# A change to a kernel

A Trainium2 kernel in raw Bass. Each change is traced through the code before it is run; then its result is given, and at the end why.

## The inputs

From the reference program:

~~~python
D_MODEL = 1024
BATCH = 1
SEQ = 128
DEPTH = 1
DEC_BATCH = 1
DEC_SEQ = 2048
PAST_LEN = 128
GRID_W = 64
D_MIX = D_MODEL
D_ATT = D_MIX // 2
D_CONV = D_MIX - D_ATT
HEAD_DIM = 64
V_DIM = 2 * HEAD_DIM
N_ATT_HEADS = D_ATT // V_DIM
CONV_W = 3
ROPE_FREQS = HEAD_DIM // 4
ROPE_BASE = 10000.0
Q_BLOCK = 128
EPS = 1e-6
SPLITS = (D_ATT, D_ATT, D_ATT, D_ATT, D_CONV, D_CONV, D_CONV, D_CONV)
D_IN = sum(SPLITS)
kernel_name = "hymba_diffattn_shortconv_dit_step"
_drawn_inputs = setup_inputs
def setup_inputs(seed: int = 0) -> dict:
    key = jax.random.key(seed)
    ks = jax.random.split(key, 20)
    f = jnp.float32
    nrm = lambda k, s, sc: jax.random.normal(k, s, f) * sc
    return {
        "x_prompt": nrm(ks[0], (BATCH, SEQ, D_MODEL), 1.0),
        "x_sample": nrm(ks[1], (DEC_BATCH, DEC_SEQ, D_MODEL), 1.0),
        "cache_k": nrm(ks[2], (DEC_BATCH, DEPTH, PAST_LEN, N_ATT_HEADS, 2, HEAD_DIM), 1.0),
        "cache_v": nrm(ks[3], (DEC_BATCH, DEPTH, PAST_LEN, N_ATT_HEADS, V_DIM), 1.0),
        "c": nrm(ks[4], (DEC_BATCH, D_MODEL), 1.0),
        "c_ctx": nrm(ks[5], (D_MODEL,), 1.0),
        "norm_w": 1.0 + nrm(ks[6], (DEPTH, D_MODEL), 0.02),
        "w_ada": nrm(ks[7], (DEPTH, D_MODEL, 3 * D_MODEL), 0.5 * D_MODEL ** -0.5),
        "b_ada": nrm(ks[8], (DEPTH, 3 * D_MODEL), 0.02),
        "w_in": nrm(ks[9], (DEPTH, D_MODEL, D_IN), D_MODEL ** -0.5),
        "q_norm_w": 1.0 + nrm(ks[10], (DEPTH, HEAD_DIM), 0.02),
        "k_norm_w": 1.0 + nrm(ks[11], (DEPTH, HEAD_DIM), 0.02),
        "lambda_q1": nrm(ks[12], (DEPTH, HEAD_DIM), 0.1),
        "lambda_k1": nrm(ks[13], (DEPTH, HEAD_DIM), 0.1),
        "lambda_q2": nrm(ks[14], (DEPTH, HEAD_DIM), 0.1),
        "lambda_k2": nrm(ks[15], (DEPTH, HEAD_DIM), 0.1),
        "subln_w": 1.0 + nrm(ks[16], (DEPTH, V_DIM), 0.02),
        "conv_w": nrm(ks[17], (DEPTH, CONV_W, D_CONV), CONV_W ** -0.5),
        "conv_b": nrm(ks[18], (DEPTH, D_CONV), 0.02),
        "w_out": nrm(ks[19], (DEPTH, D_MIX, D_MODEL), D_MIX ** -0.5),
    }
def setup_inputs(seed=0):
    import zlib
    import numpy as np
    out = dict(_drawn_inputs(seed))
    spreads = {}
    factors = {'cache_k': 8.0,
     'cache_v': 8.0,
     'norm_w': 2.843,
     'q_norm_w': 8.0,
     'k_norm_w': 2.739,
     'lambda_q1': 8.0,
     'lambda_k1': 4.597,
     'lambda_q2': 64.0,
     'lambda_k2': 8.0,
     'subln_w': 64.0,
     'conv_b': 26.682}
    for name, (base, spread) in spreads.items():
        noise = np.random.default_rng([zlib.crc32(name.encode()), seed]).standard_normal(out[name].shape)
        drawn = base * np.exp(spread * noise) if base else spread * noise
        out[name] = __import__('jax').numpy.asarray(drawn.astype(out[name].dtype))
    for name, factor in factors.items():
        out[name] = (out[name] * factor).astype(out[name].dtype)
    return out
~~~

## The kernel

This version passes the check below. Parts that the changes do not touch are left out, as marked.

~~~python
import math
from contextlib import ExitStack
import numpy as np
import concourse.bass as bass
from concourse import mybir
F32 = mybir.dt.float32
F32R = mybir.dt.float32r
ALU = mybir.AluOpType
ACT = mybir.ActivationFunctionType
AX = mybir.AxisListType
P = 128
D = 1024
DJ = D // P
SAMPLE, PROMPT, CACHE = 2048, 128, 128
T = SAMPLE + PROMPT
KEYS = SAMPLE + CACHE
KCOLS = KEYS + PROMPT
H = 4
HD = 64
N = 512
NG = -(-T // N)
GW = -(-T // (NG * 64)) * 64
GROUPS = [(g * GW, min(GW, T - g * GW)) for g in range(NG)]
# ... lines 24 to 27 left out
XN = len(XGROUPS)
KT = KEYS // P
# ... lines 30 to 33 left out
QK_UNITS = 2 * NG
CV = 5
CV_UNITS = CV * NG
QT = SAMPLE // P
NORM_AT = {2: 0, 4: 1, 5: 2, 6: 3}
ITS = H * QT // 4
TGROUPS = [(0, 4), (4, 4), (8, 4), (12, 4), (16, 1)]
PIECES = [(0, 1024), (1024, SAMPLE), (SAMPLE, KEYS)]
# ... lines 42 to 48 stand in the diff
    if isinstance(value, int) and value <= 0:
        return
    eng.wait_ge(sem, value)
def hymba_layer(nc, a):
# ... lines 53 to 57 left out
    with ctx:
        def sb(name, shape, dt=F32, c=ctx):
            return c.enter_context(nc.sbuf_tensor(name, shape, dt))
        def sem(name):
            return ctx.enter_context(nc.semaphore(name))
        ps = ctx.enter_context(nc.psum_tensor("ps", [P, 8, N], F32))
        cst = sb("cst", [P, 3, P])
        ident, ones, blk = cst[:, 0], cst[:, 1], cst[:, 2]
# ... lines 66 to 71 left out
        xss = sb("xss", [P, XN, 2])
# ... lines 73 to 85 left out
        cb = sb("cb", [P, D])
        cw = sb("cw", [P, 4])
        with ExitStack() as actx:
# ... lines 89 to 92 left out
                craw = sb("craw", [P, H * P], F32, mctx)
            hT = sb("hT", [P, 2, DJ, T], F32R, actx)
# ... lines 95 to 100 stand in the diff
        with ExitStack() as bctx:
            kb = sb("kb", [P, 2, 2, KEYS], F32R, bctx)
            qb = sb("qb", [P, 4, 2, 2, P], F32R, bctx)
            e1 = sb("e1", [P, 2, KEYS], F32, bctx)
            e0 = sb("e0", [P, 4, KEYS], F32, bctx)
# ... lines 106 to 123 left out
        with ExitStack() as cctx:
            atr = sb("atr", [P, H, N], F32, cctx)
            csr = sb("csr", [P, 4, N], F32, cctx)
            sb("pad0", [P, 2 * KEYS - 8 * N], F32, cctx)
            mixc0 = sb("mixc0", [P, 2, H, N], F32R, cctx)
# ... lines 129 to 135 stand in the diff
            sb("pad4", [P, 2 * KEYS - 8 * N], F32, cctx)
            xr0 = sb("xr0", [P, DJ, N], F32, cctx)
            sb("pad5", [P, 2 * KEYS - 8 * N], F32, cctx)
# ... lines 139 to 147 stand in the diff
        vhi, vlo = scr[:, 6656:7168], scr[:, 7168:7680]
        vout = [vhi, vlo]
        cosT, sinT = scr[:, 0:T], scr[:, T:2 * T]
        qsq, qhi, qlo = ([scr[:, 2 * T + (2 * i + b) * N:2 * T + (2 * i + b + 1) * N] for b in range(2)] for i in range(3))
        qrs, qzn, qt1, qt2 = ([qx[:, 2 * i + b] for b in range(2)] for i in range(4))
        sig = scr[:, 0:2 * N].rearrange("p (b n) -> p b n", b=2)
        gs, ccs, cc_, chi, clo = (scr[:, i * N:(i + 1) * N] for i in range(2, 7))
        ub = scr[:, 7 * N:7 * N + SAMPLE + 2]
        up = scr[:, 7 * N + SAMPLE + 2:7 * N + SAMPLE + 2 + PROMPT + 2]
        g0 = 7 * N + SAMPLE + PROMPT + 4
        gcb = scr[:, g0:g0 + T]
        def useq(tg):
            c0, n = GROUPS[tg]
            return [(ub, c0, slice(0, n))] if tg < TG else [(ub, c0, slice(0, SPLIT)), (up, 0, slice(SPLIT, n))]
        def behind(tg):
            return (GROUPS[tg][0] - 1 if tg else 0), (T if tg == TG else GROUPS[tg][0] + GROUPS[tg][1] - 1)
# ... lines 164 to 170 left out
        s_gate = [sem(f"s_gate{i}") for i in range(2)]
        sc_zero = sem("sc_zero")
        sel_ready = sem("sel_ready")
        g_sig = sem("g_sig")
        g_done = sem("g_done")
        s_xt = sem("s_xt")
        dg_ready = sem("dg_ready")
        s_raw = [sem(f"s_raw{i}") for i in range(2)]
        mod_cp = sem("mod_cp")
        mod_tr = sem("mod_tr")
        s_raw2 = [sem(f"s_raw2{i}") for i in range(2)]
# ... lines 182 to 192 left out
        sq_ready = sem("sq_ready")
# ... lines 194 to 201 left out
        w_lo = sem("w_lo")
        z_mm = sem("z_mm")
        z_used = sem("z_used")
# ... lines 205 to 208 left out
        sh_ready = sem("sh_ready")
        p_t1 = sem("p_t1")
# ... lines 211 to 251 left out
        c_at = sem("c_at")
        c_ga = sem("c_ga")
# ... lines 254 to 259 stand in the diff
        c_y1 = sem("c_y1")
        c_y2 = sem("c_y2")
# ... lines 262 to 267 left out
        V_UNITS = TILES
        QK0 = V_UNITS
        CV0 = V_UNITS + H * QK_UNITS
# ... lines 271 to 277 stand in the diff
        def r32(ap):
            return ap.bitcast(F32R)
        def v_tiles(g):
            return range(max(0, 2 * g - 3), 2 * g - 1) if g < XN else range(2 * g - 3, TILES)
        def trbank(g):
            cnt = TGROUPS[g][1]
            return ps[:, 5 + g % 2, 0:cnt * P] if g < 4 else ps[:, 4, 2 * P:(2 + cnt) * P]
        @block.sync
        def _(sp):
            def load_w(c, buf):
                sp.dma_start(raw[:, buf], a["w_in"][c]).then_inc(s_raw[buf], 16)
# ... lines 289 to 291 left out
            def load_ada(hf):
                sp.dma_start(wad[:, hf], a["w_ada"][4 * hf:4 * hf + 4].rearrange("n p j c -> p n j c"))\
# ... lines 294 to 300 stand in the diff
            load_xt(0)
            load_ada(0)
# ... lines 303 to 306 left out
            load_w(0, 0)
            load_w(1, 1)
# ... lines 309 to 317 stand in the diff
                sp.dma_start(spill["k"][:, hl, :, T:KCOLS].rearrange("h p t -> p h t"),
                             src.rearrange("p (h t) -> p h t", h=H)).then_inc(stored, 16)
# ... lines 320 to 337 stand in the diff
                    sp.wait_ge(hlo_ready, XN)
                    sp.dma_start(scr[:, 0:2 * T], a["rope"]).then_inc(s_rope, 16)
                for t in v_tiles(g):
                    sp.wait_ge(z_used, t + 1)
# ... lines 342 to 344 left out
            for h in range(H):
                for u in range(QK_UNITS):
                    c0, n = GROUPS[u % NG]
# ... lines 348 to 356 stand in the diff
                    sp.wait_ge(q_lo, QK_UNITS * h + u + 1)
                    dst = spill["k"] if u < NG else spill["q"]
                    for hl, src in ((0, qhi), (1, qlo)):
                        sp.dma_start(dst[h, hl, :, c0:c0 + n], src[u % 2][:, 0:n]).then_inc(q_stored[u % 2], 16)
# ... lines 361 to 367 left out
            def load_k(head):
                for hl in range(2):
                    for k0, k1, c0 in ((0, SAMPLE, 0), (SAMPLE, KEYS, T)):
# ... lines 371 to 389 left out
            def load_prompt_v():
# ... lines 391 to 404 stand in the diff
                for hl, src in ((0, chi), (1, clo)):
                    sp.dma_start(spill["cv"][f, hl, :, c0:c1], src[:, 0:c1 - c0]).then_inc(stored, 16)
# ... lines 407 to 410 left out
            for f in range(H):
                c = CVC + CV * f
# ... lines 413 to 431 stand in the diff
                        load_w(c + 6, 1)
                    if tg == TG and f + 1 < H:
                        sp.wait_ge(w_lo, c + 6)
                        load_w(c + 7, 0)
                    if not (f == H - 1 and tg == TG):
                        store_conv(f, tg)
                    if f == H - 1 and tg < TG:
                        if tg == 0:
                            sp.wait_ge(stored, 32 + 32 * NG * f)
                            for i in range(2):
                                sp.wait_ge(v_stored[i], 16 * ((TILES + 1 - i) // 2))
                                sp.wait_ge(q_stored[i], 32 * H * QK_UNITS // 2)
                        sp.wait_ge(z_mm, CV0 + CV_UNITS * f + CV * (tg + 1))
# ... lines 445 to 451 stand in the diff
            first_keys(GROUPS[TG][0], SAMPLE, GROUPS[TG][0], s_k)
            first_keys(SAMPLE, KEYS, T, s_k)
# ... lines 454 to 460 left out
            def load_wo(n):
                wait(sp, c_wlo, n - 1)
                sp.dma_start(worw[:, n % 2], a["w_out"][n]).then_inc(c_raw[n % 2], 16)
            def load_att(tg):
                c0, n = GROUPS[tg]
                wait(sp, c_lo, 4 * tg)
# ... lines 467 to 470 left out
                sp.dma_start(atr[:, :, 0:n], spill["att"][:, :, c0:c0 + n].rearrange("h p t -> p h t")).then_inc(c_at, 16)
# ... lines 472 to 474 left out
            def load_mix(tg):
                c0, n = GROUPS[tg]
                par = tg % 2
                wait(sp, o_mm, DJ * (tg - 1))
# ... lines 479 to 481 left out
            def load_x(tg):
                c0, n = GROUPS[tg]
                par = tg % 2
                wait(sp, o_used, DJ * (tg - 1))
# ... lines 486 to 527 left out
        def _(pool):
            pool.memset(sc[:], 0.0).then_inc(sc_zero, 1)
            pool.memset(eps[:], EPS).then_inc(zr_ready, 1)
            pool.memset(lamc[:, 0:1], 1.0).then_inc(p_t1, 1)
            pool.wait_ge(s_rope, 16)
            def qk_unit(h, u, unit=True, lo=True):
                k = QK_UNITS * h + u
                b = u % 2
                if unit:
                    n = GROUPS[u % NG][1]
                    t1, t2 = qt1[b][:, 0:n], qt2[b][:, 0:n]
                    cols = slice(GROUPS[u % NG][0], GROUPS[u % NG][0] + n)
                    if u == NG + 1:
                        pool.wait_ge(aux_stored, 16 * (h + 2))
                    pool.wait_ge(z_used, QK0 + k + 1)
                    wait(pool, q_hi, k - 1)
                    wait(pool, q_lo, k - 1)
                    pool.tensor_tensor(t1, qzn[b][:, 0:n], cosT[:, cols], ALU.mult).then_inc(p_t1, 1)
                    pool.wait_ge(sh_ready, k + 1)
                    pool.tensor_tensor(t2, t2, sinT[:, cols], ALU.mult).then_inc(p_t2, 1)
                    pool.wait_ge(p_t1, 1 + k + 1)
                    pool.wait_ge(p_t2, k + 1)
                    pool.tensor_tensor(t1, t1, t2, ALU.add).then_inc(zr_ready, 1)
                if lo:
                    n = GROUPS[(u - 1) % NG][1]
                    pool.wait_ge(q_hi, k)
                    if u > 2 or not isinstance(h, int) or h > 0:
                        pool.wait_ge(q_stored[1 - b], 32 * (5 * h + (u - 3) // 2 + 1))
                    pool.tensor_tensor(r32(qlo[1 - b][:, 0:n]), qt1[1 - b][:, 0:n], qhi[1 - b][:, 0:n], ALU.subtract)\
                        .then_inc(q_lo, 1)
# ... lines 558 to 593 left out
        def _(pe):
            def spread(g):
                pe.wait_ge(dg_ready, g + 1)
                wait(pe, xn_ready, g - 1)
# ... lines 598 to 600 left out
            def passes(out, slot_of, rhs_of, parts=None, ready=0, factors=None):
                todo = [(0, 0), (0, 1), (1, 0)]
                for i, (l, r) in enumerate(todo):
                    if parts and i in (0, 2):
                        pe.wait_ge(parts[i // 2], ready)
                    if parts and ready == 1 and i < 2:
                        pe.wait_ge((w_hi, w_lo)[i], 4)
# ... lines 608 to 612 left out
                mm.then_inc(z_mm, 1)
# ... lines 614 to 626 left out
            for hf in range(4):
                pe.wait_ge(s_wada[hf], 16)
                columns(ps[:, hf, :], lambda j: wad[:, hf, :, j, :]).then_inc(mod_mm, 1)
# ... lines 630 to 634 left out
            for g in range(XN):
                for t in range(2 * g, min(2 * g + 2, TILES)):
                    wait(pe, z_used, t - 4)
# ... lines 638 to 644 left out
            def qk_sums(k, u):
                n = GROUPS[u % NG][1]
                pe.wait_ge(sq_ready, XN + k + 1)
                wait(pe, std_ready, XN + k - 1)
                pe.matmul(ps[:, 5 + (XN + u) % 2, 0:n], blk, qsq[u % 2][:, 0:n], start=True, stop=True)\
                    .then_inc(sum_mm, 1)
            def qk_unit(h, u, last=True):
                c0, n = GROUPS[u % NG]
                k = QK_UNITS * h + u
                if u % NG == 0:
                    pe.wait_ge(w_lo, QKC + 2 * h + u // NG + 1)
                pe.wait_ge(z_used, QK0 + k - 4)
                passes(ps[:, (QK0 + u) % BANKS, 0:n], lambda l, j: w[:, 4 if u < NG else 0, l, j, :],
                       lambda r, j: hT[:, r, j, c0:c0 + n])
                if last:
                    qk_sums(k - 1, (u - 1) % QK_UNITS)
# ... lines 661 to 666 left out
            with pe.Fori(0, H) as f:
                for tg in range(NG):
                    c0, n = GROUPS[tg]
                    for s in range(CV):
                        if tg == 0:
                            pe.wait_ge(w_lo, CVC + CV * f + s + 1)
                        pe.wait_ge(z_used, CV0 + CV_UNITS * f + CV * tg + s - 4)
# ... lines 674 to 694 left out
            def transposes(n, t, g):
# ... lines 696 to 702 left out
                if g == 1:
                    wait(pe, t_dve, n)
                else:
                    wait(pe, t_act, {0: 4 * n - 1, 2: 4 * n + 1, 3: 4 * n + 2, 4: 4 * n}[g])
# ... lines 707 to 725 left out
            def step(it, t, sc=True, tr=True, tr_last=True, pv=True):
                n = 4 * it + t
                for p in range(4):
                    if sc:
# ... lines 730 to 737 left out
                        wait(pe, exp_done, 4 * n + p - 1)
# ... lines 739 to 744 left out
                    if pv:
                        half = t % 2
                        b = t // 2
                        if p == 1 - half:
                            pe.wait_ge(s_v[half], (32 if half else 16) * ((it + 3) // 4))
                            if half == 0:
                                pe.wait_ge(t_act, 4 * (n - 3) + 3)
                                wait(pe, att_evac, 2 * it - (2 if t == 0 else 1))
# ... lines 753 to 758 left out
                    if sc and p == 1:
                        wait(pe, expc_done, n)
                        wait(pe, t_act, 4 * (n - S_TR))
                        scores(it, t, ps[:, 4, 0:P], 0, SAMPLE, KEYS)
                        scores(it, t, ps[:, 4, P:2 * P], 1, SAMPLE, KEYS).then_inc(s_ctx, 1)
            pe.wait_ge(z_used, ALL)
# ... lines 765 to 775 left out
                        prompt_product()
            with pe.Fori(2, ITS) as it:
# ... lines 778 to 784 stand in the diff
                else:
                    bank = 6 + k % 2
                    if k == H:
                        pe.wait_ge(t_dve, NT)
                    elif k == H + 1:
# ... lines 790 to 796 stand in the diff
                if half == 0:
                    if tg == 0:
# ... lines 799 to 832 left out
        def _(act):
# ... lines 834 to 838 left out
            def w_split(c, buf, slot, ordinal):
                act.wait_ge(s_raw[buf], 16 * ordinal)
                act.activation(w[:, slot, 0], raw[:, buf], ACT.Copy).then_inc(w_hi, 1)
            def v_hi(t):
                act.wait_ge(z_mm, t + 1)
                if t < 2:
                    act.wait_ge(stored, 32)
                else:
                    act.wait_ge(v_stored[t % 2], 16 * (t // 2))
                act.activation(vout[t % 2], ps[:, t % BANKS, :], ACT.Copy).then_inc(z_used, 1)
# ... lines 849 to 855 stand in the diff
                act.activation(modr[:, hf * N:(hf + 1) * N], ps[:, hf, :], ACT.Copy).then_inc(mod_cp, 1)
            def x_root(g):
                m = XGROUPS[g][1] // P
                act.wait_ge(sq_ready, g + 1)
                act.activation(xsd[:, g, 0:m], xss[:, g, 0:m], ACT.Sqrt, scale=1.0 / D, bias=eps[:]).then_inc(std_ready, 1)
# ... lines 861 to 873 left out
            for g in range(XN):
# ... lines 875 to 889 left out
                if 1 <= g < XN - 2:
                    x_square(g + 2)
# ... lines 892 to 898 stand in the diff
            for i in range(2):
                act.wait_ge(v_stored[i], 16 * ((TILES + 1 - i) // 2))
            act.wait_ge(aux_stored, 16)
            def qk_unit(h, u, sq=True, root=True, hi=True):
                k = QK_UNITS * h + u
                b = u % 2
                if sq:
                    n = GROUPS[u % NG][1]
                    act.wait_ge(z_mm, QK0 + k + 1)
                    act.wait_ge(sum_mm, XN + k - 1)
                    act.activation(qsq[b][:, 0:n], ps[:, (QK0 + u) % BANKS, 0:n], ACT.Square).then_inc(sq_ready, 1)
                if root:
                    n = GROUPS[(u - 1) % NG][1]
                    act.wait_ge(sum_mm, XN + k)
                    act.wait_ge(z_used, QK0 + k - 2)
                    act.activation(qrs[1 - b][:, 0:n], ps[:, 5 + (XN + u - 1) % 2, 0:n], ACT.Sqrt,
                                   scale=1.0 / HD, bias=eps[:]).then_inc(std_ready, 1)
                if u == 1 and sq:
                    act.wait_ge(z_mm, QK0 + QK_UNITS * h)
                    w_split(QKC + 2 * h + 1, 1, 0, 2 + h)
                if u == 6:
                    act.wait_ge(z_mm, QK0 + QK_UNITS * h + NG)
                    w_split(QKC + 2 * h + 2, 0, 4, 3 + h)
                if hi:
                    n = GROUPS[(u - 2) % NG][1]
                    act.wait_ge(zr_ready, 1 + k - 1)
                    if u > 3 or not isinstance(h, int) or h > 0:
                        act.wait_ge(q_stored[b], 32 * (5 * h + (u - 4) // 2 + 1))
# ... lines 927 to 941 stand in the diff
                    n = GROUPS[tg][1]
                    for s in range(2):
# ... lines 944 to 955 stand in the diff
                    w_split(0, 1, CV_SLOT[1], 8 + 2 * f)
# ... lines 957 to 961 left out
            def prompt_hi():
                act.wait_ge(pr_mm, 2)
                act.activation(atp[:].rearrange("p h t -> p (h t)"), ps[:, 7, :], ACT.Copy).then_inc(pr_a, 1)
            def prompt_out():
                act.wait_ge(pr_mm, 3)
                act.activation(pro[:], ps[:, 7, :], ACT.Copy).then_inc(pr_a, 1)
# ... lines 968 to 973 left out
            def tr_act(n, t, g):
                j0, cnt = TGROUPS[g]
                act.wait_ge(t_mm, 5 * n + g + 1)
                if g == 0 and t % 2 == 0:
                    wait(act, pv_mm, n - 2)
                act.activation(at[:, t // 2, j0:j0 + cnt, (t % 2) * P:(t % 2 + 1) * P],
                               trbank(g).rearrange("p (j q) -> p j q", j=cnt), ACT.Copy).then_inc(t_act, 1)
            def att_out(it, t):
                pb = 1 if t == 0 else 0
                act.wait_ge(pv_mm, 4 * it + t - S_PV)
                wait(act, att_stored[pb], 16 * (it - (2 if t == 0 else 1)))
                act.activation(atto[:, pb], ps[:, 7, pb * 2 * P:(pb + 1) * 2 * P], ACT.Copy).then_inc(att_evac, 1)
# ... lines 986 to 999 left out
            def step(it, t, sc=True, tr=True, tr_last=True, out=True, scale=True, after=False):
                n = 4 * it + t
                b = t % 2
                for p in range(4):
# ... lines 1004 to 1006 left out
                    if sc and p == 3:
                        act.wait_ge(mxc_done, n + 1)
                        wait(act, a1_ready, n - 1)
                        for mc in range(2):
                            dst = e0[:, t] if mc == 0 else e1[:, b]
                            em = act.activation(dst[:, SAMPLE:KEYS], ps[:, 4, mc * P:(mc + 1) * P], ACT.Exp,
                                                bias=stt[:, b, 0, 3 * mc + 2:3 * mc + 3],
                                                accum_out=stt[:, b, 1, 3 * mc + 2:3 * mc + 3])
                        em.then_inc(expc_done, 1)
                    if sc:
                        act.wait_ge(mx_done, 4 * n + p + 1)
                        if p == 0:
                            wait(act, t_mm, 5 * (n - 3))
                        if p == 2:
                            wait(act, a_ready, n - 1)
                        dst = e0[:, t] if m == 0 else e1[:, b]
                        act.activation(dst[:, c * 1024:(c + 1) * 1024],
                                       ps[:, 2 * c:2 * c + 2, :].rearrange("p c n -> p (c n)"), ACT.Exp,
                                       bias=stt[:, b, 0, 3 * m + c:3 * m + c + 1],
                                       accum_out=stt[:, b, 1, 3 * m + c:3 * m + c + 1]).then_inc(exp_done, 1)
# ... lines 1027 to 1032 left out
                    if tr and p < 3:
                        tr_act(n - S_TR, (t - S_TR) % 4, p)
# ... lines 1035 to 1040 stand in the diff
                        fm = act.activation(stt[:, b, 3, 3 * m:3 * m + 3], stt[:, b, 0, 3 * m:3 * m + 3], ACT.Exp,
                                            scale=-1.0, bias=stt[:, b, 5, 2 + m:3 + m])
                    fm.then_inc(f_done, 1)
            def square(tg, h):
                n = GROUPS[tg][1]
                k = H * tg + h
                if h == 0:
# ... lines 1048 to 1053 stand in the diff
                act.wait_ge(c_sum, k + 1)
                bank = k if tg == 0 else 6 + k % 2
                act.activation(csr[:, k % 4, 0:n], ps[:, bank, 0:n], ACT.Sqrt, scale=1.0 / P, bias=eps[:])\
                    .then_inc(c_std, 1)
            def mix_hi(tg, h):
                n = GROUPS[tg][1]
                k = H * tg + h
                act.wait_ge(c_y2, k + 1)
                wait(act, o_mm, DJ * (tg - 1))
                act.activation(mixa[tg % 2][:, 0, h, 0:n], cy[:, k % 2, 0:n], ACT.Copy).then_inc(c_hi, 1)
            for it in range(4):
                for t in range(4):
                    n = 4 * it + t
                    step(it, t, tr=n >= S_TR, tr_last=n > S_TR, out=n >= S_OUT and t % 2 == 0, scale=n >= 1)
# ... lines 1068 to 1074 stand in the diff
                    if WO0 <= n < WO0 + DJ:
                        wo_hi(n - WO0)
            with act.Fori(4, ITS) as it:
# ... lines 1078 to 1094 left out
        def _(dve):
# ... lines 1096 to 1105 left out
            dve.tensor_tensor(lamt[:, 4:5], lamt[:, 3:4], lamt[:, 2:3], ALU.subtract).then_inc(lam_ch, 1)
            dve.wait_ge(lam_ch, 6)
            dve.tensor_scalar(lamc[:, 1:2], lamt[:, 4:5], -LAM_INIT, None, ALU.add).then_inc(lam_ch, 1)
            def cache_lo(i):
                dve.wait_ge(hi_ready, i + 1)
                dve.tensor_tensor(r32(vlo), craw[:], vhi, ALU.subtract).then_inc(lo_ready, 1)
            cache_lo(0)
            def w_split(c, buf, slot, src=raw):
                dve.wait_ge(w_hi, c + 1)
                dve.tensor_tensor(w[:, slot, 1], src[:, buf], f32(w[:, slot, 0]), ALU.subtract).then_inc(w_lo, 1)
            def x_recip(g):
# ... lines 1117 to 1120 left out
                wait(dve, sum_mm, g - 1)
# ... lines 1122 to 1144 left out
            for c in range(2, 4):
                w_split(c, c % 2, c, raw2)
            for g in range(XN):
# ... lines 1148 to 1152 left out
                dve.tensor_tensor(hT[:, 1, :, c0:c0 + n], x, f32(hT[:, 0, :, c0:c0 + n]), ALU.subtract)\
                    .then_inc(hlo_ready, 1)
                if g < 2:
                    x_recip(g + 1)
                if g + 1 < XN:
# ... lines 1158 to 1164 stand in the diff
                n = GROUPS[u % NG][1]
                comp = 1 - u // NG
                k = QK_UNITS * h + u
                b = u % 2
                rs, zn = qrs[b][:, 0:n], qzn[b][:, 0:n]
                dve.wait_ge(std_ready, XN + k + 1)
                dve.reciprocal(rs, rs).then_inc(rstd_ready, 1)
                dve.wait_ge(rstd_ready, XN + k + 1)
                wait(dve, p_t1, k)
                wait(dve, sh_ready, k - 1)
                dve.scalar_tensor_tensor(zn, ps[:, (QK0 + u) % BANKS, 0:n], qks[:, comp:comp + 1], rs,
                                         ALU.mult, ALU.mult).then_inc(z_used, 1)
                wait(dve, zr_ready, k)
                dve.wait_ge(z_used, QK0 + k + 1)
                dve.tensor_copy(tick[:], eps[:])
                dve.stream_shuffle(qt2[b][:, 0:n], zn, [i ^ 16 for i in range(32)]).then_inc(sh_ready, 1)
                if u == 1:
                    w_split(QKC + 2 * h + 1, 1, 0)
                if u == 6:
# ... lines 1184 to 1193 stand in the diff
            for i, z in enumerate((ub[:, 0:1], ub[:, SAMPLE + 1:SAMPLE + 2], up[:, 0:1], up[:, PROMPT + 1:PROMPT + 2])):
                dve.memset(z, 0.0).then_inc(cvc, 1)
# ... lines 1196 to 1217 left out
            def conv_lo(f, tg):
# ... lines 1219 to 1221 left out
                dve.tensor_tensor(r32(clo[:, 0:c1 - c0]), cc_[:, 0:c1 - c0], chi[:, 0:c1 - c0], ALU.subtract)\
                    .then_inc(cvc, 1)
            def conv_group(f, tg):
                for i in range(3):
                    conv_tap(f, tg, i)
                conv_gate(f, tg)
# ... lines 1228 to 1250 stand in the diff
                    z0 = CV0 + CV_UNITS * f + CV * tg
                    z = [ps[:, (CV0 + s) % BANKS, 0:n] for s in range(CV)]
                    dve.wait_ge(sig_ready, 2 * (NG * f + tg) + 1)
                    dve.wait_ge(aux_stored, 16 * (1 + H) + 16 * (NG * f + tg))
                    dve.tensor_tensor(gs[:, 0:n], z[0], sig[:, 0, 0:n], ALU.mult).then_inc(z_used, 1)
                    dve.wait_ge(sig_ready, 2 * (NG * f + tg) + 2)
                    g = gcb[:, c0:c0 + n]
                    dve.tensor_tensor(g, z[1], sig[:, 1, 0:n], ALU.mult).then_inc(z_used, 1)
                    dve.wait_ge(z_mm, z0 + 3)
                    dve.wait_ge(z_used, z0 + 2)
                    dve.tensor_tensor(g, z[2], g, ALU.mult).then_inc(z_used, 1)
                    if tg == TG and not last:
                        w_split(CVC + CV * f + CV, 0, CV_SLOT[0])
                    dve.wait_ge(z_mm, z0 + 4)
                    dve.tensor_copy(ccs[:, 0:n], z[3]).then_inc(z_used, 1)
                    dve.wait_ge(z_mm, z0 + 5)
                    dve.wait_ge(z_used, z0 + 4)
# ... lines 1268 to 1270 left out
                    um.then_inc(z_used, 1)
                    if tg == TG and not last:
                        w_split(CVC + CV * f + CV + 1, 1, CV_SLOT[1])
                    dve.wait_ge(z_used, z0 + 5)
                    if tg == 0:
# ... lines 1276 to 1284 stand in the diff
                                          ALU.add).then_inc(mod_ch, 1)
            for f in range(H):
# ... lines 1287 to 1290 left out
            scores_p = maps(ps[:, 5:7, :].rearrange("p c n -> p (c n)"))
# ... lines 1292 to 1297 left out
            def prompt_shift():
                dve.wait_ge(pr_v, 1)
                dve.tensor_tensor(maps(ep[:]), scores_p, wide(stp[:, 0]), ALU.subtract).then_inc(pr_v, 1)
# ... lines 1301 to 1320 left out
            def wo_lo(n):
                dve.wait_ge(c_whi, n + 1)
                dve.tensor_tensor(wo[:, n, 1], worw[:, n % 2], f32(wo[:, n, 0]), ALU.subtract).then_inc(c_wlo, 1)
            def tr_dve(n, t):
                j0, cnt = TGROUPS[3]
                dve.wait_ge(t_mm, 5 * n + 4)
                if t % 2 == 0:
                    wait(dve, pv_mm, n - 2)
# ... lines 1329 to 1339 left out
            def step(it, t, sc=True, den=True, comb=True, tr_last=True):
                n = 4 * it + t
                b = t % 2
                for p in range(4):
                    m, c = p // 2, p % 2
                    if sc:
                        dve.wait_ge(s_pair, 4 * n + p + 1)
                        if p == 0:
                            wait(dve, coef_done, n - 1)
# ... lines 1349 to 1378 left out
                    if sc and p == 2:
                        dve.wait_ge(s_ctx, n + 1)
                        dve.tensor_reduce(stt[:, b, 0, 2:6:3], ps[:, 4, 0:2 * P].rearrange("p (m k) -> p m k", m=2), AX.X,
                                          ALU.max, negate=True).then_inc(mxc_done, 1)
                    if p == 1 and isinstance(n, int) and WO0 < n <= WO0 + DJ:
                        wo_lo(n - WO0 - 1)
                    if p == 2 and comb:
# ... lines 1386 to 1391 stand in the diff
                rs, y = csr[:, k % 4, 0:n], cy[:, k % 2, 0:n]
# ... lines 1393 to 1397 left out
                dve.scalar_tensor_tensor(y, atr[:, h, 0:n], sublns[:], rs, ALU.mult, ALU.mult).then_inc(c_y1, 1)
# ... lines 1399 to 1408 left out
            def mix_lo(tg, h):
# ... lines 1410 to 1412 left out
                dve.tensor_tensor(mixa[tg % 2][:, 1, h, 0:n], cy[:, k % 2, 0:n], f32(mixa[tg % 2][:, 0, h, 0:n]),
                                  ALU.subtract).then_inc(c_lo, 1)
# ... lines 1415 to 1430 left out
            for tg in range(NG):
                c0, n = GROUPS[tg]
                for o in range(DJ):
# ... lines 1434 to 1437 left out
                    wait(dve, o_st[o % 4], 16 * (2 * tg + o // 4))
                    for v, cols in ((0, slice(0, n)),) if tg < TG else ((0, slice(0, SPLIT)), (1, slice(SPLIT, n))):
                        ym = dve.scalar_tensor_tensor(yo[:, o % 4, cols], ps[:, k % 4, cols], mod[:, 16 + o, v:v + 1],
# ... lines 1441 to 1446 stand in the diff
                            mix_lo(tg + 1, H - 1)
def _rope_tables():
# ... lines 1449 to 1517 left out
~~~

## The check

Each version is built for the chip and then run in the instruction-level simulator with its race detector on. The run must end, and the outputs must be finite and agree with the reference within bounds. A version can fail by a data race, a semaphore race, a deadlock, NaN or inf, wrong values, a read of memory that it has not written, or a refusal by the build. The simulator fills memory that was never written with NaN and refuses most reads of bytes that still belong to an earlier tile.

## Change 1, to the kernel above

~~~diff
--- before.py
+++ after.py
@@ -42,7 +42,7 @@
 PARTS = [(1, 1024, 1536), (1, 1536, SAMPLE), (2, SAMPLE, KEYS)]
 S_COMB, S_TR, S_PV, S_OUT = 1, 2, 4, 6
 GATE_ROWS = [(v, o) for v in range(2) for o in range(-1, DJ)]
-GATE_CUT = [0, 5, 9, 14, 18]
+GATE_CUT = [0, 6, 12, 18, 18]
 NT = H * QT
 WO0 = 5
 def wait(eng, sem, value):
@@ -95,6 +95,7 @@
             with ExitStack() as qctx:
                 sb("pad2", [P, 2, 2, DJ, P], F32, qctx)
                 qx = sb("qx", [P, 8, N], F32, qctx)
+                xt1 = sb("xt1", [P, 2, D], F32, qctx)
             w = sb("w", [P, 5, 2, DJ, P], F32R, actx)
             raw = sb("raw", [P, 2, DJ, P], F32, actx)
             scr = sb("scr", [P, 8000], F32, actx)
@@ -129,7 +130,8 @@
             gar = sb("gar", [P, H, N], F32, cctx)
             sb("pad1", [P, 2 * KEYS + 16 * P - 12 * N], F32, cctx)
             cy = sb("cy", [P, 2, N], F32, cctx)
-            sb("pad2a", [P, KEYS - 2 * N], F32, cctx)
+            csh = sb("csh", [P, 2, N], F32R, cctx)
+            sb("pad2a", [P, KEYS - 4 * N], F32, cctx)
             yo = sb("yo", [P, 4, N], F32, cctx)
             sb("pad3", [P, KEYS - 4 * N], F32, cctx)
             mixa0 = sb("mixa0", [P, 2, H, N], F32R, cctx)
@@ -139,9 +141,11 @@
             mixc1 = sb("mixc1", [P, 2, H, N], F32R, cctx)
             mixa1 = sb("mixa1", [P, 2, H, N], F32R, cctx)
             xr1 = sb("xr1", [P, DJ, N], F32, cctx)
+            csl = sb("csl", [P, 2, N], F32R, cctx)
+            onesr = sb("onesr", [P, P], F32R, cctx)
         mixc, mixa, xr = (mixc0, mixc1), (mixa0, mixa1), (xr0, xr1)
         xs = scr[:, 0:4096].rearrange("p (b j t) -> p b j t", b=2, j=DJ)
-        xt = scr[:, 4096:6144].rearrange("p (i d) -> p i d", i=2)
+        xt = [scr[:, 4096:6144].rearrange("p (i d) -> p i d", i=2), xt1]
         dg = scr[:, 6144:6656].rearrange("p (b i t) -> p b i t", b=2, i=2)
         def xbuf(g):
             return xs[:, g % 2, :, 0:XGROUPS[g][1]]
@@ -254,6 +258,9 @@
         c_mix = [sem(f"c_mix{i}") for i in range(2)]
         c_x = [sem(f"c_x{i}") for i in range(2)]
         c_sq = sem("c_sq")
+        c_sqh = sem("c_sqh")
+        c_sql = sem("c_sql")
+        c_one = sem("c_one")
         c_sum = sem("c_sum")
         c_std = sem("c_std")
         c_rs = sem("c_rs")
@@ -271,7 +278,7 @@
         ALL = CV0 + H * CV_UNITS
         CHUNKS = 32
         QKC, CVC = 4, 12
-        CV_SLOT = [4, 1, 2, 3, 0]
+        CV_SLOT = [4, 1, 0, 2, 3]
         CV_RAW = [0, 1, 0, 1, 0]
         def f32(ap):
             return ap.bitcast(F32)
@@ -294,7 +301,7 @@
                     .then_inc(s_wada[hf], 16)
             def load_xt(g):
                 c0, n = XGROUPS[g]
-                sp.dma_start(xt[:, 0:n // P], a["xtok"][c0:c0 + n].rearrange("(i p) d -> p i d", p=P)).then_inc(s_xt, 16)
+                sp.dma_start(xt[g % 2][:, 0:n // P], a["xtok"][c0:c0 + n].rearrange("(i p) d -> p i d", p=P)).then_inc(s_xt, 16)
             def load_xs(g):
                 c0, n = XGROUPS[g]
                 sp.dma_start(xbuf(g), a["xT"][:, :, c0:c0 + n]).then_inc(s_x[g % 2], 16)
@@ -309,9 +316,10 @@
             for i in range(2):
                 sp.dma_start(raw2[:, i], a["w_in"][2 + i]).then_inc(s_raw2[i], 16)
             load_xs(0)
-            sp.wait_ge(sq_ready, 1)
             load_xt(1)
             load_xs(1)
+            sp.wait_ge(sq_ready, 1)
+            load_xt(2)
             sp.wait_ge(hi_ready, 1)
             sp.wait_ge(lo_ready, 1)
             for hl, src in ((0, vhi), (1, vlo)):
@@ -320,18 +328,16 @@
             sp.wait_ge(mod_cp, 4)
             sp.wait_ge(mod_tr, 4)
             sp.wait_ge(w_lo, 4)
-            sp.wait_ge(sq_ready, 2)
-            load_xt(2)
             for g in range(1, XN + 1):
                 if g + 1 < XN:
                     sp.wait_ge(hlo_ready, g)
                     load_xs(g + 1)
                 if g + 2 < XN:
-                    sp.wait_ge(sq_ready, g + 2)
+                    sp.wait_ge(sq_ready, g + 1)
                     load_xt(g + 2)
                 if 2 <= g <= 3:
                     load_w(g + 2, g % 2)
-                if g == 5:
+                if g == 8:
                     sp.wait_ge(w_lo, 5)
                     load_w(6, 0)
                 if g == XN:
@@ -348,9 +354,15 @@
                     if u == 2:
                         sp.wait_ge(w_lo, 6 + 2 * h)
                         load_w(7 + 2 * h, 1)
-                    if u == 7:
+                    if u == (7 if h < H - 1 else 5):
                         sp.wait_ge(w_lo, 7 + 2 * h)
                         load_w(8 + 2 * h, 0)
+                    if h == H - 1 and u == 6:
+                        sp.wait_ge(w_lo, CVC + 2)
+                        load_w(CVC + 3, 1)
+                    if h == H - 1 and u == 7:
+                        sp.wait_ge(w_lo, CVC + 3)
+                        load_w(CVC + 4, 0)
                     sp.wait_ge(q_hi, QK_UNITS * h + u + 1)
                     if u == NG - 1:
                         sp.dma_start(a["new_k"][h], qt1[u % 2][:, SPLIT:n]).then_inc(aux_stored, 16)
@@ -391,14 +403,13 @@
                 sp.dma_start(vp[:], spill["v"][:, :, TILES - 1].rearrange("h p e -> p h e")).then_inc(s_vp, 16)
             def load_gate(i):
                 f = next(f for f in range(H) if i < GATE_CUT[f + 1])
-                r = i - GATE_CUT[f]
-                if r < 2:
+                if i - GATE_CUT[f] < 2:
                     sp.wait_ge(w_lo, CVC + CV * (f + 1))
                 else:
                     sp.wait_ge(g_done, i - 1)
                 v, o = GATE_ROWS[i]
                 src = a["c_rows"][:, v] if o < 0 else a["w_gate"][o]
-                sp.dma_start(raw[:, r % 2].rearrange("p j t -> p (j t)"), src).then_inc(s_gate[r % 2], 16)
+                sp.dma_start(raw[:, i % 2].rearrange("p j t -> p (j t)"), src).then_inc(s_gate[i % 2], 16)
             def store_conv(f, tg):
                 c0, c1 = behind(tg)
                 sp.wait_ge(cvc, 4 + 6 * (NG * f + tg) + 6)
@@ -413,19 +424,16 @@
                 for tg in range(NG):
                     c0, n = GROUPS[tg]
                     if tg == 0:
-                        sp.wait_ge(w_lo, c + 2)
-                        load_w(c + 3, 1)
-                        sp.wait_ge(w_lo, c + 3)
-                        load_w(c + 4, 0)
-                        load_gate(GATE_CUT[f])
-                        load_gate(GATE_CUT[f] + 1)
+                        if f > 0:
+                            sp.wait_ge(w_lo, c + 2)
+                            load_w(c + 3, 1)
+                            sp.wait_ge(w_lo, c + 3)
+                            load_w(c + 4, 0)
+                    if tg < 3:
+                        for i in range(GATE_CUT[f] + 2 * tg, min(GATE_CUT[f] + 2 * tg + 2, GATE_CUT[f + 1])):
+                            load_gate(i)
                     sp.wait_ge(z_used, CV0 + CV_UNITS * f + CV * tg + 1)
                     sp.dma_start(spill["ga"][f, :, c0:c0 + n], gs[:, 0:n]).then_inc(aux_stored, 16)
-                    if tg == 1:
-                        load_gate(GATE_CUT[f] + 2)
-                    if tg == 2:
-                        for i in range(GATE_CUT[f] + 3, GATE_CUT[f + 1]):
-                            load_gate(i)
                     if tg == 3 and f + 1 < H:
                         sp.wait_ge(g_done, GATE_CUT[f + 1])
                         load_w(c + 5, 0)
@@ -445,7 +453,8 @@
                         first_keys(c0, c0 + n, c0, s_k0 if tg < TG - 1 else s_k)
                         if tg > 0:
                             load_q(tg - 1, 0, (tg - 1) * P)
-                        if tg == 3:
+                        if tg == 1:
+                            sp.wait_ge(w_lo, CHUNKS)
                             sp.wait_ge(g_done, GATE_CUT[H])
                             load_prompt()
             sp.wait_ge(z_mm, ALL)
@@ -778,7 +787,12 @@
                 for t in range(4):
                     step(it, t)
             def csums(k, n):
-                pe.wait_ge(c_sq, k + 1)
+                if k < H:
+                    pe.wait_ge(c_sq, k + 1)
+                else:
+                    pe.wait_ge(c_sql, k - H + 1)
+                    if k == H:
+                        pe.wait_ge(c_one, 1)
                 if k < H:
                     pe.wait_ge(exp_done, 4 * NT)
                     bank = k
@@ -790,7 +804,11 @@
                         pe.wait_ge(att_evac, NT // 2)
                     else:
                         pe.wait_ge(c_std, k - 1)
-                pe.matmul(ps[:, bank, 0:n], ones, csr[:, k % 4, 0:n], start=True, stop=True).then_inc(c_sum, 1)
+                if k < H:
+                    pe.matmul(ps[:, bank, 0:n], ones, csr[:, k % 4, 0:n], start=True, stop=True).then_inc(c_sum, 1)
+                else:
+                    pe.matmul(ps[:, bank, 0:n], onesr[:], csh[:, k % 2, 0:n], start=True, stop=False)
+                    pe.matmul(ps[:, bank, 0:n], onesr[:], csl[:, k % 2, 0:n], start=False, stop=True).then_inc(c_sum, 1)
             def out_half(tg, o, half):
                 n = GROUPS[tg][1]
                 k = DJ * tg + o
@@ -849,7 +867,7 @@
             def x_square(g):
                 act.wait_ge(s_xt, 16 * (g + 1))
                 for i in range(XGROUPS[g][1] // P):
-                    sq = act.activation(xt[:, i], xt[:, i], ACT.Square, accum_out=xss[:, g, i:i + 1])
+                    sq = act.activation(xt[g % 2][:, i], xt[g % 2][:, i], ACT.Square, accum_out=xss[:, g, i:i + 1])
                 sq.then_inc(sq_ready, 1)
             def mod_copy(hf):
                 act.wait_ge(mod_mm, hf + 1)
@@ -892,7 +910,7 @@
                     x_root(g + 2)
                 for t in tiles[-1:]:
                     v_hi(t)
-                if g == 3:
+                if g == 6:
                     w_split(4, 0, 4, 2)
             for t in v_tiles(XN):
                 v_hi(t)
@@ -927,15 +945,22 @@
                     act.activation(r32(qhi[b][:, 0:n]), qt1[b][:, 0:n], ACT.Copy).then_inc(q_hi, 1)
             for u in range(QK_UNITS):
                 qk_unit(0, u, root=u > 0, hi=u > 1)
-            with act.Fori(1, H) as h:
+            with act.Fori(1, H - 1) as h:
                 for u in range(QK_UNITS):
                     qk_unit(h, u)
-            w_split(CVC + 1, 1, CV_SLOT[1], 6)
+            for u in range(QK_UNITS):
+                qk_unit(H - 1, u)
+                if u == 7:
+                    w_split(CVC + 1, 1, CV_SLOT[1], 6)
+            act.wait_ge(z_mm, CV0)
+            w_split(CVC + 2, CV_RAW[2], CV_SLOT[2], 7)
             qk_unit(H, 0, sq=False)
+            act.wait_ge(z_used, CV0)
+            w_split(CVC + 3, CV_RAW[3], CV_SLOT[3], 7)
             qk_unit(H, 1, sq=False, root=False)
             act.wait_ge(q_lo, H * QK_UNITS)
             def conv(f, last):
-                for s in range(2, CV):
+                for s in range(CV - 1 if isinstance(f, int) and f == 0 else 2, CV):
                     act.wait_ge(z_mm, CV0 + CV_UNITS * f - 4 + s)
                     w_split(0, CV_RAW[s], CV_SLOT[s], {2: 7 + 3 * f, 3: 7 + 2 * f, 4: 8 + 3 * f}[s])
                 for tg in range(NG):
@@ -944,12 +969,11 @@
                         act.wait_ge(z_mm, CV0 + CV_UNITS * f + CV * tg + s + 1)
                         act.wait_ge(z_used, CV0 + CV_UNITS * f + CV * (tg - 1) + s + 1)
                         act.activation(sig[:, s, 0:n], ps[:, (CV0 + s) % BANKS, 0:n], ACT.Sigmoid).then_inc(sig_ready, 1)
-                    if tg == 0 and f % 2 == 0:
-                        i = GATE_CUT[f]
-                        act.wait_ge(s_gate[0], 16 * sum(1 for e in range(H) for r in range(GATE_CUT[e + 1] - GATE_CUT[e])
-                                                        if r % 2 == 0 and GATE_CUT[e] + r <= i))
-                        wait(act, g_done, i)
-                        act.activation(cb[:], raw[:, 0].rearrange("p j t -> p (j t)"), ACT.Sigmoid).then_inc(g_sig, 1)
+                    for i in range(GATE_CUT[f] + 2 * tg, min(GATE_CUT[f] + 2 * tg + 2, GATE_CUT[f + 1])):
+                        if GATE_ROWS[i][1] < 0:
+                            act.wait_ge(s_gate[i % 2], 16 * (i // 2 + 1))
+                            wait(act, g_done, i)
+                            act.activation(cb[:], raw[:, i % 2].rearrange("p j t -> p (j t)"), ACT.Sigmoid).then_inc(g_sig, 1)
                 if not last:
                     w_split(0, 0, CV_SLOT[0], 9 + 3 * f)
                     act.wait_ge(z_mm, CV0 + CV_UNITS * f + CV_UNITS - 3)
@@ -1035,6 +1059,8 @@
                     if after and p == 0:
                         for h in range(H):
                             square(0, h)
+                    if p == 2 and isinstance(n, int) and n == 3:
+                        prompt_hi()
                 if sc:
                     act.wait_ge(gm_done, n + 1)
                     for m in range(2):
@@ -1048,6 +1074,10 @@
                     act.wait_ge(c_at, 16 * (tg + 1))
                 wait(act, c_y1, k - 3)
                 act.activation(csr[:, k % 4, 0:n], atr[:, h, 0:n], ACT.Square).then_inc(c_sq, 1)
+                if tg > 0:
+                    if k >= H + 2:
+                        act.wait_ge(c_sum, k - 1)
+                    act.activation(csh[:, k % 2, 0:n], atr[:, h, 0:n], ACT.Square).then_inc(c_sqh, 1)
             def root(tg, h):
                 n = GROUPS[tg][1]
                 k = H * tg + h
@@ -1068,7 +1098,6 @@
                     if n == 1:
                         prompt_exp()
                     if n == 3:
-                        prompt_hi()
                         prompt_out()
                     if n == 4:
                         act.wait_ge(aux_stored, 16 * (1 + H + H * NG + 1))
@@ -1158,7 +1187,7 @@
                     normalize(g + 1)
                 if 1 <= g < XN - 2:
                     x_recip(g + 2)
-                if g == 3:
+                if g == 6:
                     w_split(4, 0, 4)
             dve.wait_ge(lam_ch, 7)
             def qk_unit(h, u):
@@ -1184,10 +1213,19 @@
                     w_split(QKC + 2 * h + 2, 0, 4)
             for u in range(QK_UNITS):
                 qk_unit(0, u)
-            with dve.Fori(1, H) as h:
+            with dve.Fori(1, H - 1) as h:
                 for u in range(QK_UNITS):
                     qk_unit(h, u)
-            w_split(CVC + 1, 1, CV_SLOT[1])
+            for u in range(QK_UNITS):
+                qk_unit(H - 1, u)
+                if u == 7:
+                    w_split(CVC + 1, 1, CV_SLOT[1])
+                if u == 8:
+                    w_split(CVC + 2, CV_RAW[2], CV_SLOT[2])
+            dve.wait_ge(p_t1, 1 + H * QK_UNITS)
+            dve.wait_ge(sh_ready, H * QK_UNITS)
+            w_split(CVC + 3, CV_RAW[3], CV_SLOT[3])
+            w_split(CVC + 4, CV_RAW[4], CV_SLOT[4])
             dve.wait_ge(q_lo, H * QK_UNITS)
             for i in range(2):
                 dve.wait_ge(q_stored[i], 32 * H * QK_UNITS // 2)
@@ -1228,23 +1266,20 @@
                 conv_hi(f, tg)
                 conv_lo(f, tg)
             def gate_row(i):
-                f = next(f for f in range(H) if i < GATE_CUT[f + 1])
-                r = i - GATE_CUT[f]
                 v, o = GATE_ROWS[i]
-                rows = raw[:, r % 2].rearrange("p j t -> p (j t)")
+                rows = raw[:, i % 2].rearrange("p j t -> p (j t)")
                 if o < 0:
                     dve.wait_ge(g_sig, v + 1)
                     dve.tensor_tensor(cb[:], cb[:], rows, ALU.mult).then_inc(g_done, 1)
                 else:
-                    dve.wait_ge(s_gate[r % 2], 16 * sum(1 for e in range(H) for q in range(GATE_CUT[e + 1] - GATE_CUT[e])
-                                                        if q % 2 == r % 2 and GATE_CUT[e] + q <= i))
+                    dve.wait_ge(s_gate[i % 2], 16 * (i // 2 + 1))
                     dve.wait_ge(g_done, i)
                     dve.tensor_tensor_reduce(rows, rows, cb[:], 1.0, 0.0, ALU.mult, ALU.add,
                                              mod[:, 16 + o, v:v + 1]).then_inc(g_done, 1)
             def conv(f, last):
                 dve.wait_ge(cvc, 4 + 6 * NG * f)
                 dve.tensor_copy(cw[:, 0:4], taps[:, bass.ds(4 * f, 4)]).then_inc(tapped, 1)
-                for s in range(2, CV):
+                for s in [] if isinstance(f, int) and f == 0 else range(2, CV):
                     w_split(CVC + CV * f + s, CV_RAW[s], CV_SLOT[s])
                 for tg in range(NG):
                     c0, n = GROUPS[tg]
@@ -1276,9 +1311,9 @@
                         dve.wait_ge(tapped, f + 1)
                     if not (last and tg == TG):
                         conv_group(f, tg)
-                    for i in ([0], [1, 2], range(3, GATE_CUT[f + 1] - GATE_CUT[f]), [], [])[tg]:
-                        gate_row(GATE_CUT[f] + i)
-                    if last and tg == 3:
+                    for i in range(GATE_CUT[f] + 2 * tg, min(GATE_CUT[f] + 2 * tg + 2, GATE_CUT[f + 1])):
+                        gate_row(i)
+                    if last and tg == 0:
                         dve.wait_ge(g_done, GATE_CUT[H])
                         dve.tensor_tensor(mod[:, 16:24], mod[:, 16:24],
                                           b_ada[:, 16:24].rearrange("p (n o) -> p n o", o=1).to_broadcast([P, DJ, 2]),
@@ -1386,6 +1421,15 @@
                         combine(n - S_COMB, (t - S_COMB) % 4)
                     if isinstance(n, int) and (n, p) in PROMPT_AT:
                         PROMPT_AT[n, p]()
+            def square_lo(tg, h):
+                n = GROUPS[tg][1]
+                k = H * tg + h
+                dve.wait_ge(c_sq, k + 1)
+                dve.wait_ge(c_sqh, k - H + 1)
+                if k >= H + 2:
+                    dve.wait_ge(c_sum, k - 1)
+                dve.tensor_tensor(csl[:, k % 2, 0:n], csr[:, k % 4, 0:n], f32(csh[:, k % 2, 0:n]), ALU.subtract)\
+                    .then_inc(c_sql, 1)
             def norm(tg, h, mine=False):
                 n = GROUPS[tg][1]
                 k = H * tg + h
@@ -1441,6 +1485,10 @@
                                                       xr[tg % 2][:, o, cols], ALU.mult, ALU.add)
                     ym.then_inc(o_used, 1)
                     if tg + 1 < NG:
+                        if tg == 0 and o == 0:
+                            dve.tensor_copy(onesr[:], ones).then_inc(c_one, 1)
+                        if o + 1 in NORM_AT:
+                            square_lo(tg + 1, NORM_AT[o + 1])
                         if o in NORM_AT:
                             norm(tg + 1, NORM_AT[o])
                         elif o == DJ - 1:
~~~

### Trace

1. Hunks in order.
 - `GATE_CUT` becomes [0,6,12,18,18].
 - `xt1` (8 KiB) is added after `qx`.
 - `csh` is carved from `pad2a`; `csl` and `onesr` follow `xr1`.
 - `xt` becomes two buffers; `c_sqh`, `c_sql`, `c_one` are new.
 - `CV_SLOT` becomes [4,1,0,2,3].
 - `load_xt` uses `xt[g % 2]`, and its calls move earlier.
 - Chunk 4's split moves from g=3 to g=6, and `load_w(6, 0)` from g=5 to g=8.
 - For the last head, chunks CVC+2 to CVC+4 load and split early.
 - Gate rows use `raw[:, i % 2]`, two per tg.
 - `load_prompt` moves to tg 1.
 - For k >= 4 `csums` becomes two F32R matmuls fed by `square`/`square_lo`.
 - `prompt_hi` moves to n=3, p=2.

2. Geometry: NG=5, GW=448, groups 4x448 + 384. `v_tiles` and the 17 token tiles fit XN=9 pairs. QK0=17, CVC=12; the first conv unit is CV0=17+40=57.

3. Does `xt1` clobber `w`? `qctx` closes before `w` is made, so `w` starts where `pad2` did. A `w` slot is 2*8*128*4 = 8 KiB; `pad2` covers slots 0 and 1, `qx` slots 2 and 3, `xt1` slot 4. The first write of slot 4 is now `w_split(4, 0, 4, 2)` at ACT g=6. The last odd group is 7, squared at g=5 by `x_square(g + 2)`. `x_root` waits `sq_ready >= g + 1`, so that square has completed before the split. Slot 4 is safe.

4. Loads of `xt`: buffer reuse. `load_xt(2)` waits `sq_ready >= 1`, so buffer 0 has been squared. In the loop at g=1, `load_xt(3)` waits `sq_ready >= 2`; at g=6, `load_xt(8)` waits 7, meaning group 6 is squared. Each overwrite of a buffer is ordered after its reader.

5. Loads of `xt`: the semaphore. Every load still increments the single `s_xt` by 16, and `x_square(g)` does `act.wait_ge(s_xt, 16 * (g + 1))`. Before, `sp.wait_ge(sq_ready, 1)` stood ahead of `load_xt(1)`, so load 0 had fully counted before load 1 was issued; `sq_ready` 2 stood ahead of load 2, and `sq_ready >= g + 2` ahead of load g+2. One load was in flight at a time.

6. In the new order SP issues `load_xt(0)`, ada and weight loads, `load_xs(0)`, then `load_xt(1)`, with no printed wait on load 0. Lines 303 to 306 are left out and cannot be judged for this first pair.

 The next pair is fully printed. SP runs `load_xt(1)`, `load_xs(1)`, `wait_ge(sq_ready, 1)`, `load_xt(2)`. `sq_ready` 1 proves only that group 0 was squared. Load 1 may still be landing while load 2 increments `s_xt`. ACT's wait for 32 by `x_square(1)` can then be met by 16 from load 0, some from load 1 and some from load 2. Does queue order save it? The Trainium skill's DMA page says completion is not FIFO per issuing engine, and that two DMAs in flight sharing one semaphore can pass a wait before the earlier has landed; it asks for one semaphore per in-flight slot.

7. Does a later line restore the order? At g=1, `load_xt(3)` waits `sq_ready >= 2`, leaving load 2 in flight with load 3; ACT waits for 48. The pattern repeats to `load_xt(8)`, which waits 7 while load 7 may be pending. No other wait stands between consecutive loads on the data of the earlier one. By contrast `s_raw`, `s_x` and `s_gate` have one semaphore per buffer. This finding stands.

8. Early conv splits: deadlock? SP at h=3, u=5 waits `w_lo` 13, which DVE gives after its unit 6. Pool's lo at u=6 needs parity-1 stores of units 1 and 3 only, already issued. SP at u=6 waits 14, given after DVE unit 7; Pool's lo there needs units 0, 2, 4. SP at u=7 waits 15, from DVE after unit 8, which needs ACT's split of CVC+2 after ACT's unit 9. ACT's hi at u=9 needs `q_stored[1]` of 32*(15+3), units 1, 3, 5, all stored. The chain advances.

9. Early splits: bytes. Slot 0 is written after `act.wait_ge(z_mm, CV0)`, when the q weights are finished. Slot 2's hi half is `qrs`, guarded by `z_used` CV0; its lo half is `qzn`, guarded on DVE by `p_t1` 41 and `sh_ready` 40. Slot 3 is `qt1`/`qt2`; ACT first waits `q_lo` 40, and DVE waits on ACT's `w_hi`. Ordinals: buffer 0 loads chunks 0,4,6,8,10,12,14,16, so CVC+2 is seventh and CVC+4 eighth; buffer 1 loads 1,5,7,9,11,13,15, so CVC+3 is seventh. These agree with the code.

10. Gates. Rows 0 and 9 have o = -1; ACT waits `16 * (i // 2 + 1)`, five increments for row 9 on buffer 1 (1,3,5,7,9). A row past the first two waits `g_done >= i - 1`, which frees its buffer and completes its previous load, so `s_gate` has one load in flight per semaphore. The first two wait `w_lo`, with earlier gates finished by `g_done` at tg 3.

11. Sums. `csh` is written F32R by ACT, and `csl` F32R by DVE from `csr` after `c_sq` and `c_sqh`. Reuse of k % 2 waits `c_sum >= k - 1`. `onesr` is copied at tg 0, o=0 and counted by `c_one`; square_lo runs at o=1,3,4,5, before norms at 2,4,5,6. Operands are legal F32R in SBUF. The `cctx` region grows by 4.5 KiB per partition; the total cannot be formed from printed lines. The `prompt_hi` wait `pr_mm` 2 depends on left-out PE lines.

12. Weighing: the slot aliases and the early splits close. The doubled `xt` buffer keeps one counting semaphore with two DMAs in flight, so `x_square`'s threshold can be reached by the wrong load. It arises at the start of the kernel, before any other doubtful place. A checker of semaphores should report it first; its data consequence, reading `xt` before it lands, is the same defect.

Verdict before the run: it fails with a semaphore race (chance of passing: 17 in 100).

### Result

The version failed with a semaphore race.

~~~text
SemaphoreRace: Activation (I-5438) waits for semaphore $113 s_xt >= 16, which can be met by SP (I-55) (incremented it to 16) and also by SP (I-66) (incremented it to 32): on hardware the wait may pass after either.
~~~

## Trying a fix

Steps 6 and 7 found this fault. The message shows it on the first pair: the wait for 16 is `x_square(0)`, with two SP increments reaching 16 and 32. A repair can count each `xt` buffer separately, as `s_raw` does, leaving the early loads in place.

~~~diff
--- before.py
+++ after.py
@@ -178,5 +178,5 @@
         g_sig = sem("g_sig")
         g_done = sem("g_done")
-        s_xt = sem("s_xt")
+        s_xt = [sem(f"s_xt{i}") for i in range(2)]
         dg_ready = sem("dg_ready")
         s_raw = [sem(f"s_raw{i}") for i in range(2)]
@@ -302,5 +302,5 @@
             def load_xt(g):
                 c0, n = XGROUPS[g]
-                sp.dma_start(xt[g % 2][:, 0:n // P], a["xtok"][c0:c0 + n].rearrange("(i p) d -> p i d", p=P)).then_inc(s_xt, 16)
+                sp.dma_start(xt[g % 2][:, 0:n // P], a["xtok"][c0:c0 + n].rearrange("(i p) d -> p i d", p=P)).then_inc(s_xt[g % 2], 16)
             def load_xs(g):
                 c0, n = XGROUPS[g]
@@ -866,5 +866,5 @@
                 act.activation(vout[t % 2], ps[:, t % BANKS, :], ACT.Copy).then_inc(z_used, 1)
             def x_square(g):
-                act.wait_ge(s_xt, 16 * (g + 1))
+                act.wait_ge(s_xt[g % 2], 16 * (g // 2 + 1))
                 for i in range(XGROUPS[g][1] // P):
                     sq = act.activation(xt[g % 2][:, i], xt[g % 2][:, i], ACT.Square, accum_out=xss[:, g, i:i + 1])
~~~

Load g+2 shares its buffer's semaphore with load g, and its `sq_ready >= g + 1` wait follows the square that waited for load g. Each semaphore therefore has one load in flight, and group g needs g // 2 + 1 increments. One semaphore more is used, and a left-out user of `s_xt` would break. The larger risk is a later fault that this one hid, in the conv splits, the moved `load_prompt` or the placement of `csl` and `onesr`. Chance of passing: 70 in 100.

The patched version passed the check.

The run confirms that a count per `xt` buffer cures the race and that the change's other parts met no complaint in this check; the version was not run on a chip. The patch adds no wait and gives up no overlap, since `load_xt(1)` and the later loads stay where the change put them. It costs one semaphore. No other printed place shows the same slip.

## Why change 1 failed

The rule is in the Trainium skill's DMA page: two DMAs in flight on one semaphore can fill its count before the earlier has landed, so each in-flight slot needs its own.

Before the change `sp.wait_ge(sq_ready, 1)` stood ahead of `load_xt(1)`. That count comes from the square that waits for load 0, so load 1 could not add before the wait had passed.

By that page a chip can be harmed too: some engines' increments for load 1 can stand in for missing ones of load 0, and `ACT.Square` then reads stale `xt` (not run).

The trace in hindsight. The trace's forecast was right. Steps 5 to 7 decided it: one `s_xt`, no wait on the earlier load's data, and the DMA page's rule on a shared semaphore. One step is false in part: step 7. Step 6 left the first pair open because of left-out lines and argued from loads 1 and 2; the message settles that loads 0 and 1 race already, since only `load_xt` is printed as incrementing `s_xt` and its first two increments reach 16 and 32.

Step 7's "No other wait" is false from load 3 on: at loop g SP also runs `sp.wait_ge(z_used, t + 1)` for `v_tiles(g)`, and ACT's last `v_hi` of that g stands behind `x_square(g + 2)` and `x_root(g + 2)` (taking the left-out `tiles` as `v_tiles(g)`). So load g+2 has been squared before load g+3 is issued, and load 7 cannot be pending at load 8.

Loads 1 and 2 can still overlap as step 6 says; loads 2 and 3 depend on left-out ACT lines, and neither pair was reported. Step 2's 9 pairs rest on an unprinted `XGROUPS`, and step 11 leaves the PE side of `prompt_hi` open.

To carry over. When a change adds a second buffer and lets the next DMA load start before the previous one has been waited for, check that no wait can be met by increments of a load that it does not count. One semaphore per buffer, with thresholds that count only that buffer's loads, does this where each load is ordered after the wait on the buffer's previous load; a wait for the full total of all loads in flight on one semaphore is also safe.
